# A change to a kernel

A Trainium2 kernel in Tile. Each change is traced through the code before it is run; then its result is given, and at the end why.

## The inputs

From the reference program:

~~~python
D_MODEL = 1024
BATCH = 1
SEQ = 1024
DEPTH = 1
N_Q_HEADS = 8
N_KV_HEADS = 2
HEAD_DIM = 64
WINDOW = 128
ATTN_BLOCK = WINDOW
ROPE_THETA = 10000.0
MLSTM_HEADS = 4
MLSTM_HEAD_DIM = 128
MLSTM_CHUNK = 64
CONV_WIDTH = 4
D_FF = -(-8 * D_MODEL // (3 * 256)) * 256
NORM_EPS = 1e-6
ATTN_Q_WIDTH = N_Q_HEADS * HEAD_DIM
ATTN_KV_WIDTH = N_KV_HEADS * HEAD_DIM
MLSTM_WIDTH = MLSTM_HEADS * MLSTM_HEAD_DIM
IN_SPLIT_SIZES = (ATTN_Q_WIDTH, ATTN_KV_WIDTH, ATTN_KV_WIDTH,
                  MLSTM_WIDTH, MLSTM_WIDTH, MLSTM_WIDTH, MLSTM_WIDTH,
                  MLSTM_HEADS, MLSTM_HEADS, D_MODEL, D_MODEL)
IN_WIDTH = sum(IN_SPLIT_SIZES)
RET_HEADS = 8
DSA_HEADS = 8
RET_WIDTH = RET_HEADS * HEAD_DIM
DSA_WIDTH = DSA_HEADS * HEAD_DIM
MIX_WIDTH = RET_WIDTH + DSA_WIDTH
IDX_HEADS = 8
IDX_DIM = 64
TOPK_MAX = 256
RET_CHUNK = 128
Q_BLOCK = 128
D_FF_2 = 2816
CONV_WIDTH_2 = 3
EPS = 1e-6
_drawn_inputs = setup_inputs
def setup_inputs(seed=0):
    out = dict(first_inputs(seed))
    for name, value in second_inputs(seed + 1).items():
        if name != "x":
            out[name + "_2"] = value
    return out
def setup_inputs(seed=0):
    import zlib
    import numpy as np
    out = dict(_drawn_inputs(seed))
    spreads = {}
    factors = {'conv_b': 8.0,
     'attn_sinks': 7.722,
     'mix_norm_post_2': 4.027,
     'ffn_norm_pre_2': 3.753,
     'ffn_norm_post_2': 5.511,
     'conv_b_2': 7.57}
    for name, (base, spread) in spreads.items():
        noise = np.random.default_rng([zlib.crc32(name.encode()), seed]).standard_normal(out[name].shape)
        drawn = base * np.exp(spread * noise) if base else spread * noise
        out[name] = __import__('jax').numpy.asarray(drawn.astype(out[name].dtype))
    for name, factor in factors.items():
        out[name] = (out[name] * factor).astype(out[name].dtype)
    return out
~~~

## The kernel

This version passes the check below. Parts that the changes do not touch are left out, as marked.

~~~python
import itertools
import math
from contextlib import ExitStack
import numpy as np
import concourse.bass as bass
from concourse import mybir
F32 = mybir.dt.float32
F32R = mybir.dt.float32r
BF16 = mybir.dt.bfloat16
I32 = mybir.dt.int32
AF = mybir.ActivationFunctionType
ALU = mybir.AluOpType
AX = mybir.AxisListType
P = 128
S = 1024
D = 1024
NT = S // P
KT = D // P
NF = 22
EPS = 1e-6
HALF = 512
# ... lines 22 to 26 left out
C_NORMW = C_CONVB + 8
C_GPREM = C_NORMW + 4
NCOLS = C_GPREM + 8
# ... lines 30 to 42 left out
def pipeline(n, stages):
    for step in range(n + len(stages) - 1):
        for k in reversed(range(len(stages))):
            if stages[k] and 0 <= step - k < n:
                stages[k](step - k)
class Steps:
    def __init__(self):
        self.now, self.due, self.quota = 0, {}, 0.0
    def at(self, lag, fn, early=False):
        self.due.setdefault((self.now + lag, early), []).append(fn)
    def run(self, early=False):
        for fn in self.due.pop((self.now, early), []):
            fn()
class Builder:
    def __init__(self, tc, I, out, dbg=None):
        self.tc, self.nc, self.I, self.out, self.dbg = tc, tc.nc, I, out, dbg or {}
    def pool(self, es, name, bufs=1, space=None):
        kw = dict(name=name, bufs=bufs, reuse_waits="tile")
        if space is not None:
            kw["space"] = space
        return es.enter_context(self.tc.tile_pool(**kw))
    def setup(self, es):
        nc = self.nc
        self.split_engine = nc.vector
        self.big = self.pool(es, "big", 3)
        self.wp = self.pool(es, "wp")
        self.cp = self.pool(es, "cp")
        self.rows = self.pool(es, "rows", 3)
        self.psp = es.enter_context(self.tc.tile_pool(name="psp", bufs=8, space=bass.MemoryType.PSUM))
        self.dram = es.enter_context(self.tc.tile_pool(name="dram", bufs=1, space=bass.MemoryType.DRAM))
        self.ident = self.cp.tile([P, P], F32, name="ident")
        nc.sync.dma_start(self.ident, self.I["ident"])
        self.cols = self.cp.tile([P, NCOLS], F32, name="cols")
        nc.sync.dma_start(self.cols, self.I["cols"])
        self.shift_f = self.cp.tile([P, KT], F32, name="shift_f")
        self.ones = self.cp.tile([P, P], F32, name="ones")
        nc.vector.memset(self.ones, 1.0)
        self.ccol = self.cp.tile([P, KT], F32, name="ccol")
# ... lines 81 to 86 stand in the diff
        return self.psp.tile([P, 512], F32, tag="pd", bufs=4, name="pd")
    def bigtile(self, shape, dt):
        return self.big.tile(shape, dt, tag="big", name="big")
    def weights(self, src, n=2048, dst=None):
        nc = self.nc
        raw = self.wp.tile([P, n], F32, tag="raw", bufs=1, name="raw")
        nc.sync.dma_start(raw, src)
        hi = dst([P, n]) if dst else self.wp.tile([P, n], F32R, tag="whi", bufs=2, name="whi")
        nc.scalar.activation(hi, raw, AF.Copy)
        lo = dst([P, n]) if dst else self.wp.tile([P, n], F32R, tag="wlo", bufs=2, name="wlo")
        self.split_engine.tensor_tensor(out=lo, in0=raw, in1=hi.bitcast(F32), op=ALU.subtract)
        return hi, lo
    def mm3(self, ps, lh, ll, rh, rl, start, stop):
        mm = self.nc.tensor.matmul
        mm(ps, lh, rh, start=start, stop=False)
        mm(ps, lh, rl, start=False, stop=False)
        mm(ps, ll, rh, start=False, stop=stop)
    def row(self, src):
        t = self.rows.tile([P, D], F32, tag="row", name="row")
        self.nc.sync.dma_start(t, src.partition_broadcast(P))
        return t
    def rstd(self, pool, ssum, n, width, eps=EPS):
        nc = self.nc
        v = pool.tile([P, width], F32, tag="rs_v", bufs=8, name="rs_v")
        nc.vector.tensor_scalar(v, ssum, 1.0 / n, eps, op0=ALU.mult, op1=ALU.add)
        r = pool.tile([P, width], F32, tag="rs_r", bufs=8, name="rs_r")
        nc.gpsimd.tensor_tensor(out=r, in0=v, in1=self.mhalf[:, :width], op=ALU.pow)
        return r
    def norm_rows(self, pool, x, xn, arow):
        nc = self.nc
        junk = pool.tile([P, D], BF16, tag="junk", bufs=1, name="junk")
        ss = pool.tile([P, 1], F32, tag="ss", bufs=8, name="ss")
        nc.scalar.activation(junk, x, AF.Square, accum_out=ss)
        r = self.rstd(pool, ss, D, 1)
        nc.vector.scalar_tensor_tensor(xn, x, r, arow, op0=ALU.mult, op1=ALU.mult)
    def transpose_split(self, x, c0, tbl, big, kt0, nkt, shift=None):
        nc = self.nc
        for g in range(0, nkt, 4):
# ... lines 125 to 128 left out
            src = ps[:, : n * P].rearrange("p (k t) -> p k t", k=n)
            hi = big[:, 0, kt0 + g : kt0 + g + n, tbl * P : (tbl + 1) * P]
# ... lines 131 to 139 left out
    def out_proj(self, pool, bigs, unit0, x_src, x_dst, grow, arow, shift, w0):
# ... lines 141 to 144 left out
        def part(u, w, tb):
# ... lines 146 to 148 left out
            junk = pool.tile([P, D], BF16, tag="junk", bufs=1, name="junk")
            nc.scalar.activation(junk[:, :256], ps[:, :256], AF.Square, accum_out=sss[:, tb, u : u + 1])
        def finish(tb):
            xin = pool.tile([P, D], F32, tag="xin", bufs=2, name="xin")
            nc.sync.dma_start(xin, x_src[tb * P : (tb + 1) * P, :])
            ss = pool.tile([P, 1], F32, tag="ss1", bufs=8, name="ss1")
# ... lines 155 to 159 left out
        def turn(tb):
            if tb % 4 == 0:
                nxt.append(self.bigtile([P, 2, KT, HALF], F32R))
            self.transpose_split(mix[:, tb, :], 0, tb % 4, nxt[-1], 0, KT, shift)
# ... lines 164 to 173 left out
    def ffn(self, pool, bigs, unit_gu, unit_dn, conv, x_src, x_dst, grow, arow):
        nc = self.nc
        acc = None
        nxt = []
        if True:
# ... lines 179 to 182 left out
                wh, wl = self.weights(self.I["wu"][unit_gu + f], dst=hid_tile if f == 0 else None)
# ... lines 184 to 221 left out
            def down(gs):
                nonlocal acc
                ws = [self.weights(self.I["wu"][unit_dn + g]) for g in gs]
                if acc is None:
                    acc = self.bigtile([P, NT, D], F32)
                for tb in range(NT):
                    tok = slice(tb * P, (tb + 1) * P)
# ... lines 229 to 245 left out
            def finish(tb):
                a = acc[:, tb, :]
                if arow is None:
                    if tb == 0:
                        nxt.append(self.bigtile([P, NT, D], F32))
                    xin = nxt[0][:, tb, :]
                else:
                    xin = pool.tile([P, D], F32, tag="xin", bufs=2, name="xin")
                nc.sync.dma_start(xin, x_src[tb * P : (tb + 1) * P, :])
                ss = pool.tile([P, 1], F32, tag="ss1", bufs=8, name="ss1")
                junk = pool.tile([P, D], BF16, tag="junk", bufs=1, name="junk")
# ... lines 257 to 259 left out
                nc.vector.scalar_tensor_tensor(xin, a, r, xin, op0=ALU.mult, op1=ALU.add)
                nc.sync.dma_start(x_dst[tb * P : (tb + 1) * P, :], xin)
                if arow is not None:
                    self.norm_rows(pool, xin, a, arow)
            def turn(tb):
                if tb % 4 == 0:
                    nxt.append(self.bigtile([P, 2, KT, HALF], F32R))
                self.transpose_split(acc[:, tb, :], 0, tb % 4, nxt[-1], 0, KT)
# ... lines 268 to 274 left out
                    gate_up(ready)
                    ready += 1
                if ready < NF and len(groups) == NF // 2 or ready < NF - 3:
                    gate_up(ready)
                    ready += 1
                down(gs)
            if arow is not None:
# ... lines 282 to 296 stand in the diff
        g = (R_GPOSTM, None, R_GPREF, R_GPOSTF)[j]
        c0 = D * (2 + j)
        acc = tile()
        nc.gpsimd.memset(acc, 0.0)
        nc.sync.dma_start(acc[0:1, :], self.I["b_ada"][:, c0 : c0 + D])
        raws = []
        for k in range(KT + 1):
            if k < KT:
                raws.append(tile())
                nc.sync.dma_start(raws[k], self.I["w_ada"][k * P : (k + 1) * P, c0 : c0 + D])
            if k:
                nc.vector.scalar_tensor_tensor(acc, raws[k - 1], self.ccol[:, k - 1 : k], acc, op0=ALU.mult, op1=ALU.add)
                yield
        if g is None:
            ps = self.pd()
            for k in range(KT):
                nc.tensor.matmul(ps[:, k : k + 1], acc[:, k * P : (k + 1) * P], self.ones[:, 0:1], start=True, stop=True)
            nc.scalar.activation(self.shift_f, ps[:, :KT], AF.Copy)
            return
        gv = tile()
        nc.sync.dma_start(gv[0:1, :], self.I["rowvecs"][g : g + 1, :])
        for c in range(2):
            cs = slice(c * 512, (c + 1) * 512)
            ps = self.pd()
            nc.tensor.matmul(ps, self.ones, acc[:, cs], start=True, stop=True)
# ... lines 322 to 372 stand in the diff
        for k in range(KT):
            w = slice(k * n, (k + 1) * n)
            self.mm3(ps[:, :n], big[:, 0, k, tok], big[:, 1, k, tok], wh[:, w], wl[:, w], k == 0, k == KT - 1)
        return ps
    def feat_major(self, bigs, h, wh, wl, j, n=256):
        ps = self.pd()
        for k in range(KT):
# ... lines 380 to 396 stand in the diff
            steps.at(lag, lambda i=i: piece(i), early=True)
        return w
    def t1k(self, name):
        return self.mx.tile([P, 256], F32, tag="t1k", bufs=self.rings[0], name=name)
    def t2k(self, name, dt=F32):
        return self.mx.tile([P, 512], dt, tag="t2k", bufs=self.rings[1], name=name)
    def rotate(self, src, heads, tb):
# ... lines 404 to 407 left out
        sv, av, bv = (x.rearrange("p (h d) -> p h d", d=64) for x in (src, a, b))
        nc.vector.tensor_tensor(out=av, in0=sv, in1=cos[:, None, :].to_broadcast([P, heads, 64]), op=ALU.mult)
        for o, i in ((0, 32), (32, 0)):
            nc.vector.tensor_tensor(
                out=bv[:, :, o : o + 32], in0=sv[:, :, i : i + 32],
                in1=sin[:, None, o : o + 32].to_broadcast([P, heads, 32]), op=ALU.mult)
        nc.gpsimd.tensor_tensor(out=a, in0=a, in1=b, op=ALU.add)
        return a
    def split_keys(self, k, st):
        nc = self.nc
        v = st.rearrange("p (h v e d) -> p h v e d", h=2, v=2, e=2)
        for h in range(2):
# ... lines 420 to 428 stand in the diff
            nc.scalar.activation(
                dst[:, :, tb * P : (tb + 1) * P], ps[:, h * 256 : (h + 1) * 256].rearrange("p (v t) -> p v t", t=P), AF.Copy)
    def split_heads(self, src):
        nc = self.nc
        st = self.t2k("qs", F32R)
        v = st.rearrange("p (h v d) -> p h v d", h=4, v=2)
        sv = src.rearrange("p (h d) -> p h d", d=64)
        nc.scalar.activation(v[:, :, 0, :], sv, AF.Copy)
        nc.gpsimd.tensor_tensor(out=v[:, :, 1, :], in0=sv, in1=v[:, :, 0, :].bitcast(F32), op=ALU.subtract)
        return st
    def stack_heads(self, st, dst):
        nc = self.nc
        ps = self.ps()
# ... lines 442 to 455 stand in the diff
            out=r, in0=pos[:, :, None].to_broadcast([P, NT, 32]), in1=inv[:, None, :].to_broadcast([P, NT, 32]), op=ALU.mult)
        for scale in (4096.0, 1.0):
            nc.vector.tensor_scalar(k, r, 1.0 / (2 * math.pi * scale), MAGIC, op0=ALU.mult, op1=ALU.add)
            nc.vector.tensor_scalar(k, k, MAGIC, None, op0=ALU.subtract)
            for piece in TWO_PI:
                nc.vector.scalar_tensor_tensor(r, k, -piece * scale, r, op0=ALU.mult, op1=ALU.add)
        cs = self.rows.tile([P, 2, NT, 64], F32, tag="row", name="cs1")
        cos, sin = cs[:, 0], cs[:, 1]
        lim = 3.1415925
        c = tmp.tile([P, NT, 32], F32, name="rc")
        nc.vector.tensor_scalar(c, r, math.pi / 2, None, op0=ALU.add)
        nc.vector.tensor_scalar(k, c, math.pi, -2 * math.pi, op0=ALU.is_gt, op1=ALU.mult)
        nc.vector.tensor_add(c, c, k)
        for t in (r, c):
            nc.vector.tensor_scalar(t, t, lim, -lim, op0=ALU.min, op1=ALU.max)
        nc.scalar.activation(sin[:, :, 32:64], r, AF.Sin)
        nc.scalar.activation(cos[:, :, 0:32], c, AF.Sin)
        nc.vector.tensor_copy(cos[:, :, 32:64], cos[:, :, 0:32])
        nc.vector.tensor_scalar(sin[:, :, 0:32], sin[:, :, 32:64], -1.0, None, op0=ALU.mult)
        self.cos, self.sin = cos, sin
    def swa_keys(self, steps, kt, va, gates):
        nc = self.nc
        def project(tb, ps):
            k = self.rotate(ps[:, :128], 2, tb)
            nc.scalar.activation(va[:, tb, :], ps[:, 128:256], AF.Copy)
# ... lines 481 to 487 stand in the diff
        sink, nsink = self.sinks[:, g * 4 : (g + 1) * 4], self.nsinks[:, g * 4 : (g + 1) * 4]
        def project(tb, ps):
            q = self.rotate(ps[:, :256], 4, tb)
            nk = 2 if tb else 1
            n = nk * P
            it = {}
            def split():
                it["q"] = self.split_heads(q)
            def turn():
                it["qt"] = self.t2k("qt", F32R)
                self.stack_heads(it["q"], it["qt"])
            def scores():
                keys = slice((tb + 1 - nk) * P, (tb + 1) * P)
# ... lines 501 to 503 left out
                for a in range(2):
                    s = self.t2k("sws")
                    it["s"].append(s)
# ... lines 507 to 517 left out
                es = self.mx.tile([P, 4], F32, tag="sw_es", bufs=3, name="sw_es")
# ... lines 519 to 540 left out
            def scale():
                den = it["den"]
                nc.vector.reciprocal(den, den)
                y = it["yn"] = self.t1k("y")
                nc.vector.tensor_tensor(
                    out=y.rearrange("p (h d) -> p h d", d=64), in0=it["y"][:, :256].rearrange("p (h d) -> p h d", d=64),
                    in1=den[:, :, None].to_broadcast([P, 4, 64]), op=ALU.mult)
# ... lines 548 to 576 left out
        nc.scalar.activation(e, e, AF.Exp, scale=-1.0)
# ... lines 578 to 583 left out
        nc.scalar.activation(e, e, AF.Ln, bias=1.0)
# ... lines 585 to 627 left out
        ps = self.ps()
# ... lines 629 to 634 left out
        big = self.bigtile([P, 8 * S], F32)
# ... lines 636 to 655 left out
        st = {"qk": qk, "tho": tho}
# ... lines 657 to 664 left out
    def mlstm_pair(self, steps, pool, p, st):
# ... lines 666 to 738 left out
        def finish(h, c):
# ... lines 740 to 748 left out
            def turn():
                for j in range(2):
                    nc.tensor.transpose(pys[j][:, c * P : (c + 1) * P], y[:, j * P : (j + 1) * P], self.ident)
                if c == 3:
                    for j in range(2):
                        yt = self.t2k("lnt")
                        hd = 2 * p + j
                        nc.vector.tensor_scalar(yt, pys[j], self.cols[:, C_NORMW + hd : C_NORMW + hd + 1], 0.5, op0=ALU.mult, op1=ALU.mult)
                        nc.sync.dma_start(self.ym[:, hd, h * HALF : (h + 1) * HALF], yt)
# ... lines 758 to 769 left out
        self.nc.scalar.activation(tg, ps, AF.Tanh, scale=0.5)
        self.nc.sync.dma_start(dst[:, 2 * u + j, h * HALF : (h + 1) * HALF], tg)
    def merge_load(self, dst, src, k):
        nc = self.nc
        raw = self.rows.tile([P, S], F32, tag="row", name="yraw")
# ... lines 775 to 777 left out
    def merge_unit(self, steps, out, u):
        nc = self.nc
        ts = {}
        def fetch(j, h):
            f, tok = 2 * u + j, slice(h * HALF, (h + 1) * HALF)
            ts[j, h] = []
            for b in range(2):
                tg = self.mx.tile([P, HALF], F32, tag=f"mtg{b}", bufs=3 - b, name="mtg")
                nc.sync.dma_start(tg, (self.tga, self.tgm)[b][:, f, tok])
                ts[j, h].append(tg)
        def part(j, h, b, ps):
# ... lines 789 to 792 left out
            if b == 0:
                if (j, h) != (1, 1):
                    steps.at(1, lambda: fetch(j + (h == 1), 1 - h), early=True)
                return
            f = 2 * u + j
            def add():
                nc.gpsimd.tensor_tensor(out=sm, in0=sm, in1=tg, op=ALU.add)
            def split():
                hi = out[h][:, 0, f, :]
                nc.scalar.activation(hi, sm, AF.Copy, scale=0.5)
                nc.vector.scalar_tensor_tensor(out[h][:, 1, f, :], sm, 0.5, hi.bitcast(F32), op0=ALU.mult, op1=ALU.subtract)
# ... lines 804 to 810 stand in the diff
        self.ym = self.dram.tile([P, 4, S], F32, name="ym_d")
        self.tga = self.dram.tile([P, KT, S], F32, name="tga_d")
        self.tgm = self.dram.tile([P, KT, S], F32, name="tgm_d")
# ... lines 814 to 820 stand in the diff
        bg = []
        def tick(body, pace=1.0):
            steps.run(early=True)
            steps.quota += pace
            while steps.quota >= 1:
                steps.quota -= 1
                if bg and next(bg[0], bg) is bg:
                    bg.pop(0)
            body()
            steps.run()
            steps.now += 1
# ... lines 832 to 848 stand in the diff
                    part = self.merge_unit(steps, out, u)
                    for j in range(2):
                        for h in range(2):
                            for b in range(2):
                                def body():
                                    ps = self.pd()
                                    tok = slice(h * HALF, (h + 1) * HALF)
                                    for k in range(4):
                                        c = slice(b * 1024 + k * 256 + j * P, b * 1024 + k * 256 + (j + 1) * P)
# ... lines 858 to 868 stand in the diff
                    else:
                        if u == 3:
                            p = int(name[4])
                            st, conv, values, ogate = self.mlstm_units(lambda: self.mls, p)
                        fn = values if u == 2 else ogate
                    for tb in range(NT):
                        tick(lambda: fn(tb, self.tok_major(bigs, tb, *w, n)), pace)
                else:
                    if name[:4] == "pair":
                        fn, pace = (lambda j, h, ps: conv(u, j, h, ps)), 0.38
                    else:
                        if u == 0:
                            self.mlstm_pair(steps, self.mls, p, st)
                        if (name, u) == ("gm", 3):
                            assert not bg
                            es2.close()
                            self.mx, self.rings = self.pool(es2, "mg"), (0, 2)
                            ys = [self.bigtile([P, 2, 4, S], F32R), self.mx.tile([P, 2, 4, S], F32R, name="ysplit")]
                            for k in range(4):
                                steps.at(k, lambda k=k: self.merge_load(ys[0], self.ya, k))
                                steps.at(4 + k, lambda k=k: self.merge_load(ys[1], self.ym, k))
                            out = [self.bigtile([P, 2, KT, HALF], F32R) for _ in range(2)]
                        fn, pace = (lambda j, h, ps: self.branch_gate((self.tga, self.tgm)[p], u, j, h, ps)), 0.38
                    for j in range(2):
                        for h in range(2):
                            ps = self.pd()
                            for half in range(2):
                                def body():
                                    for k in range(4 * half, 4 * half + 4):
                                        c = slice(k * 256 + j * P, k * 256 + (j + 1) * P)
                                        self.mm3(ps, w[0][:, c], w[1][:, c], bigs[h][:, 0, k, :], bigs[h][:, 1, k, :], k == 0, k == KT - 1)
                                    if half:
                                        fn(j, h, ps)
                                tick(body, pace)
                if (name, u) == ("pair0", 3):
                    es2.close()
                    self.mx, self.rings = self.pool(es2, "mls"), (3, 10)
                    self.mls = self.mx
                    bg += [self.ada_rest(j) for j in range(4)]
                w = w2
            while bg:
                if next(bg[0], bg) is bg:
                    bg.pop(0)
            while steps.due:
# ... lines 913 to 938 stand in the diff
        nc.sync.dma_start(cs, I["cossin2"])
        self.cos, self.sin = cs[:, 0], cs[:, 1]
        self.causal = pool.tile([P, P], F32, name="causal")
        nc.sync.dma_start(self.causal, I["causal"])
        self.upper = pool.tile([P, P], F32, name="upper")
        nc.sync.dma_start(self.upper, I["upper"])
        self.rtab = pool.tile([P, 16], F32, name="rtab")
        nc.sync.dma_start(self.rtab, I["rtab"])
    @staticmethod
    def chunks(n):
        return [(0, n)] if n <= 512 else [(0, n // 2), (n // 2, n // 2)]
    def index_unit(self, steps, kit):
        nc = self.nc
        def project(tb, ps):
            nc.scalar.activation(self.wabs[:, tb, :], ps[:, 128:136], AF.Abs, scale=(8 * 64) ** -0.5)
            nc.scalar.activation(self.wsgn[:, tb, :], ps[:, 128:136], AF.Sign)
            nc.scalar.activation(self.av[:, tb, :], ps[:, 136:200], AF.Copy)
# ... lines 956 to 962 stand in the diff
        def project(tb, ps):
            q = self.rotate(ps[:, :256], 4, tb)
            qt = next(qring)
            n = (tb + 1) * P
            box = []
            def scores(h):
                hd = 4 * u + h
                rl = self.rows.tile([P, S], F32, tag="row", name="rl")
                for c0, cn in self.chunks(n):
                    ps = self.pd()
                    for v in range(2):
                        nc.tensor.matmul(ps[:, :cn], qt[:, h * P : (h + 1) * P], kit[:, v, c0 : c0 + cn], start=v == 0, stop=v == 1)
                    nc.scalar.activation(rl[:, c0 : c0 + cn], ps[:, :cn], AF.Relu, scale=self.wabs[:, tb, hd : hd + 1])
# ... lines 976 to 983 left out
            steps.at(1, lambda: box.append(self.split_heads(q)), early=True)
            steps.at(2, lambda: self.stack_heads(box[0], qt), early=True)
# ... lines 986 to 988 left out
    def top_k(self, isc):
# ... lines 990 to 999 left out
        for i, tb in enumerate(tbs):
# ... lines 1001 to 1003 left out
        def count(f, i, op, out):
            w = (tbs[i] + 1) * P
            junk = self.mx.tile([P, S], BF16, tag="tk_junk", bufs=1, name="tk_junk")
            nc.vector.tensor_scalar(junk[:, :w], isc[tbs[i]], f[:, i : i + 1], 0.0, op0=op, op1=ALU.add, accum_out=out[:, i : i + 1])
        def signs(f, i):
            w = (tbs[i] + 1) * P
            junk = self.mx.tile([P, S], BF16, tag="tk_junka", bufs=1, name="tk_junka")
# ... lines 1011 to 1038 left out
        lo, hi, up = (tile(k, I32) for k in ("lo", "hi", "up"))
        lo, hi, ua = lo[:, a0:], hi[:, a0:], up[:, a0:]
        nc.vector.tensor_scalar(lo, ta, 0xFFFF, None, op0=ALU.bitwise_and)
        nc.vector.tensor_scalar(lo, lo, 1.0, None, op0=ALU.add)
        nc.vector.tensor_scalar(hi, ta, 16, 0xFFFF, op0=ALU.logical_shift_right, op1=ALU.bitwise_and)
# ... lines 1044 to 1046 left out
        nc.vector.scalar_tensor_tensor(ua, hi, 16, lo, op0=ALU.logical_shift_left, op1=ALU.bitwise_or)
# ... lines 1048 to 1060 left out
        for i, tb in reversed(list(enumerate(tbs))):
# ... lines 1062 to 1080 left out
        big = self.bigtile([P, 8 * S], F32)
# ... lines 1082 to 1088 left out
        def turn(v, dst, tb):
            ps = self.ps()
            for j in range(2):
                nc.tensor.transpose(ps[:, j * P : (j + 1) * P], v[:, j * P : (j + 1) * P], self.ident)
            nc.scalar.activation(dst[:, :, tb * P : (tb + 1) * P], ps[:, :256].rearrange("p (j t) -> p j t", j=2), AF.Copy)
# ... lines 1094 to 1180 left out
        for i, tb in enumerate((NT - 1 - k, k)):
# ... lines 1182 to 1187 left out
        pos, dens = {}, {}
        def start():
            for tb in tbs:
                pos[tb] = self.psp.tile([P, 512], F32, tag="py", bufs=1, name="py") if tb == tbs[0] else self.pd()
# ... lines 1192 to 1214 left out
        def turn(s, pts):
            for c, c0 in enumerate(range(0, NT + 1, 4)):
                m = min(4, NT + 1 - c0)
                ps = self.ps()
                for b in range(m):
                    nc.tensor.transpose(ps[:, b * P : (b + 1) * P], s[:, (c0 + b) * P : (c0 + b + 1) * P], self.ident)
                pt = self.t2k("dpt")
                if c == 1:
                    nc.vector.tensor_copy(pt[:, : m * P], ps[:, : m * P])
                else:
                    nc.scalar.activation(pt[:, : m * P], ps[:, : m * P], AF.Copy)
                pts.append(pt)
# ... lines 1227 to 1244 left out
    def block2_mixer(self, bigs):
        nc = self.nc
        ET = mybir.EngineType
        self.ret = self.dram.tile([P, 4, S], F32, name="ret_d")
        self.aq = self.dram.tile([S, 512], F32, name="aq_d")
        wu = lambda name, g=0: self.I["wu"][UNITS[name] + g]
        with ExitStack() as es:
# ... lines 1252 to 1263 left out
            self.kat = pool.tile([P, 2, S], F32R, name="kat")
# ... lines 1265 to 1279 left out
            for i, (name, g) in enumerate(units):
                tbs = range(2 if name == "iq" else 0, NT)
                m = len(tbs)
                if name == "kx":
                    fn = self.index_unit(steps, kit)
                elif name == "iq":
                    fn = self.index_scores(steps, g, kit, qring, isc)
                elif name == "aq":
                    fn = self.sparse_queries(g)
                else:
                    if name == "rq":
                        ret = self.retention_units(steps, g)
                    fn = ret[name]
                nxt = units[i + 1] if i + 1 < len(units) else ("wout2", 0)
                w2 = self.weights_later(steps, wu(*nxt), range(m - 4, m))
# ... lines 1295 to 1316 left out
            def ret_part(i, eng):
                h, kt = divmod(i, 4)
                raw = self.rows.tile([P, HALF], F32, tag="row", name="rraw")
                nc.sync.dma_start(raw, self.ret[:, kt, h * HALF : (h + 1) * HALF])
                hi = out[h][:, 0, kt, :]
                nc.scalar.activation(hi, raw, AF.Copy)
                eng.tensor_tensor(out=out[h][:, 1, kt, :], in0=raw, in1=hi.bitcast(F32), op=ALU.subtract)
            for k in range(NT // 2):
                head = self.sparse_pair(steps, k, qts, sring, isc, out)
                for h in range(8):
                    if h == 1 and k < NT // 2 - 1:
                        nxt = load(k + 1, 0)
                    if (k, h) == (0, 2):
                        w2 = self.weights_later(steps, wu("wout2", 1), range(4, 8))
                    steps.run(early=True)
                    head(h)
                    steps.run()
                    if k and h in (3, 5):
                        ret_part(2 * k - 2 + h // 5, nc.gpsimd)
                    steps.now += 1
# ... lines 1337 to 1339 left out
            while steps.due:
                steps.run(early=True)
                steps.run()
                steps.now += 1
        return out, (w, w2)
    def run(self):
        I = self.I
        vec = lambda i: self.row(I["rowvecs"][i : i + 1, :])
        mod = lambda i: self.row(self.modrow[i : i + 1, :])
        with ExitStack() as es:
            self.setup(es)
# ... lines 1351 to 1358 stand in the diff
                bigs = self.ffn(pool, bigs, UNITS["gu"], UNITS["dn"], False, x1, x2, mod(3), vec(R_MPRE2))
            bigs, w0 = self.block2_mixer(bigs)
            with ExitStack() as es2:
                pool = self.pool(es2, "of2")
                bigs = self.out_proj(pool, bigs, UNITS["wout2"], x2, x3, vec(R_MPOST2), vec(R_FPRE2), None, w0)
                self.ffn(pool, bigs, UNITS["gu2"], UNITS["dn2"], True, x3, self.out, vec(R_FPOST2), None)
INV_FREQ = (np.float64(10000.0) ** (-np.arange(32) / 32.0)).astype(np.float32)
def _unit(w, cols):
    w = w[:, cols]
    return np.ascontiguousarray(w.reshape(-1, P, w.shape[1]).transpose(1, 0, 2)).reshape(P, -1)
def _pairs(w, n, width=256):
    return [_unit(w, slice(i * width, (i + 1) * width)) for i in range(n)]
def _gate_up(g, u):
    return [_unit(np.concatenate([g[:, i * P : (i + 1) * P], u[:, i * P : (i + 1) * P]], 1), slice(None)) for i in range(NF)]
def _down(w):
    return [_unit(w[i * 256 : (i + 1) * 256], slice(None)) for i in range(NF // 2)]
def _unit_table():
    t, n = {}, 0
    for name, count in (("qa", 2), ("pair0", 4), ("pair1", 4), ("ga", 4), ("gm", 4), ("br", 4), ("wout", 4), ("gu", NF),
# ... lines 1378 to 1382 left out
UNITS = _unit_table()
def host_arrays(inp):
# ... lines 1385 to 1401 left out
    w2 = a["w_in_2"][0]
# ... lines 1403 to 1430 left out
    sel = np.zeros((36, 4, P), f)
    for h in range(4):
        sel[h, h] = sel[32 + h, h] = 1
# ... lines 1434 to 1443 left out
    pos = np.arange(P)[:, None]
# ... lines 1445 to 1465 left out
~~~

## The check

Each version is built for the chip and then run in the instruction-level simulator with its race detector on. The run must end, and the outputs must be finite and agree with the reference within bounds. A version can fail by a data race, a semaphore race, a deadlock, NaN or inf, wrong values, a read of memory that it has not written, or a refusal by the build. The simulator fills memory that was never written with NaN and refuses most reads of bytes that still belong to an earlier tile. Tile gives a tile its slot at its first write; tiles of one tag take their slots in the order in which the code first writes them, while other ready work may be reordered; a deadlock over slots is found when the kernel is built.

## Change 1, to the kernel above

~~~diff
--- before.py
+++ after.py
@@ -81,6 +81,8 @@
         nc.sync.dma_start(self.ccol, self.I["c"])
         self.mhalf = self.cp.tile([P, 8], F32, name="mhalf")
         nc.vector.memset(self.mhalf, -0.5)
+        self.zeros = self.cp.tile([P, 8], F32, name="zeros")
+        nc.vector.memset(self.zeros, 0.0)
     def ps(self):
         return self.psp.tile([P, 512], F32, tag="pa", bufs=3, name="pa")
     def pd(self):
@@ -282,15 +284,6 @@
                 turn(NT - 2)
                 turn(NT - 1)
         return nxt
-    def ada_part(self, acc, stage, c0):
-        nc = self.nc
-        n = acc.shape[1]
-        nc.gpsimd.memset(acc, 0.0)
-        nc.sync.dma_start(acc[0:1, :], self.I["b_ada"][:, c0 : c0 + n])
-        for k in range(KT):
-            raw = stage(k)
-            nc.sync.dma_start(raw, self.I["w_ada"][k * P : (k + 1) * P, c0 : c0 + n])
-            nc.vector.scalar_tensor_tensor(acc, raw, self.ccol[:, k : k + 1], acc, op0=ALU.mult, op1=ALU.add)
     def ada_rest(self, j):
         nc = self.nc
         tile = lambda: self.rows.tile([P, D], F32, tag="row", name="row")
@@ -322,51 +315,65 @@
             nc.vector.scalar_tensor_tensor(acc[0:1, cs], ps[0:1, :], 1.0 if j == 2 else 0.0, gv[0:1, cs], op0=ALU.add, op1=ALU.mult)
             yield
         nc.sync.dma_start(self.modrow[j : j + 1, :], acc[0:1, :])
-    def first_norm(self):
-        nc = self.nc
-        bigs = []
+    def first_norm(self, pool, gp):
+        nc, I = self.nc, self.I
         xt = self.bigtile([P, KT, S], F32)
         stg = [self.bigtile([P, 4, 2048], F32) for _ in range(2)]
-        with ExitStack() as es:
-            pool = self.pool(es, "n1")
-            acc = pool.tile([P, 2048], F32, name="ada_acc")
-            ss = pool.tile([P, NT], F32, name="n1_ss")
-            xs = []
-            for tb in range(NT):
-                xin = pool.tile([P, D], F32, tag="xin", bufs=4, name="xin")
-                nc.sync.dma_start(xin, self.I["x"][tb * P : (tb + 1) * P, :])
-                xs.append(xin)
-            self.ada_part(acc, lambda k: stg[k // 4][:, k % 4, :], 0)
-            def stat(tb):
-                junk = pool.tile([P, D], BF16, tag="junk", bufs=1, name="junk")
-                nc.scalar.activation(junk, xs[tb], AF.Square, accum_out=ss[:, tb : tb + 1])
-                r = self.rstd(pool, ss[:, tb : tb + 1], D, 1)
-                nc.scalar.activation(xs[tb], xs[tb], AF.Copy, scale=r)
-            def turn(tb):
-                for g in range(2):
-                    ps = self.ps()
-                    for k in range(4):
-                        kt = g * 4 + k
-                        nc.tensor.transpose(ps[:, k * P : (k + 1) * P], xs[tb][:, kt * P : (kt + 1) * P], self.ident)
-                    nc.scalar.activation(xt[:, g * 4 : g * 4 + 4, tb * P : (tb + 1) * P], ps.rearrange("p (k t) -> p k t", k=4), AF.Copy)
-            pipeline(NT, [stat, turn])
-            ps = self.pd()
-            for j in range(2 * KT):
-                nc.tensor.matmul(ps[:, j : j + 1], acc[:, j * P : (j + 1) * P], self.ones[:, 0:1], start=True, stop=True)
-            ab = pool.tile([P, 2, KT], F32, name="n1_ab")
-            nc.scalar.activation(ab[:, 1, :], ps[:, 0:KT], AF.Copy)
-            nc.vector.scalar_tensor_tensor(ab[:, 0, :], ps[:, KT : 2 * KT], 1.0, self.cols[:, C_GPREM : C_GPREM + KT], op0=ALU.add, op1=ALU.mult)
-            for h in range(2):
-                big = self.bigtile([P, 2, KT, HALF], F32R)
-                bigs.append(big)
-                for k in range(KT):
-                    src = xt[:, k, h * HALF : (h + 1) * HALF]
-                    nc.vector.tensor_scalar(src, src, ab[:, 0, k : k + 1], ab[:, 1, k : k + 1], op0=ALU.mult, op1=ALU.add)
-                    hi = big[:, 0, k, :]
-                    nc.scalar.activation(hi, src, AF.Copy)
-                    eng = nc.gpsimd if k % 3 == 2 else nc.vector
-                    eng.tensor_tensor(out=big[:, 1, k, :], in0=src, in1=hi.bitcast(F32), op=ALU.subtract)
-        return bigs
+        acc = pool.tile([P, 2048], F32, name="ada_acc")
+        ss = pool.tile([P, NT], F32, name="n1_ss")
+        eps = pool.tile([P, 1], F32, name="n1_eps")
+        nc.gpsimd.memset(eps, EPS)
+        nc.gpsimd.memset(acc, 0.0)
+        xs = []
+        ada = lambda k: nc.sync.dma_start(stg[k // 4][:, k % 4, :], I["w_ada"][k * P : (k + 1) * P, 0:2048])
+        for tb in range(NT):
+            xin = pool.tile([P, D], F32, tag="xin", bufs=6, name="xin")
+            nc.sync.dma_start(xin, I["x"][tb * P : (tb + 1) * P, :])
+            xs.append(xin)
+            if tb == 5:
+                self.load_rope(gp)
+                nc.sync.dma_start(acc[0:1, :], I["b_ada"][:, 0:2048])
+            if tb >= 5:
+                ada(tb - 5)
+        for k in range(3, KT):
+            ada(k)
+        def stat(tb):
+            junk = pool.tile([P, D], BF16, tag="junk", bufs=1, name="junk")
+            m = ss[:, tb : tb + 1]
+            nc.scalar.activation(junk, xs[tb], AF.Square, scale=D ** -0.5, accum_out=m)
+            nc.gpsimd.tensor_tensor(out=m, in0=m, in1=eps, op=ALU.add)
+            nc.gpsimd.tensor_tensor(out=m, in0=m, in1=self.mhalf[:, 0:1], op=ALU.pow)
+        def scale(tb):
+            nc.scalar.activation(xs[tb], xs[tb], AF.Copy, scale=ss[:, tb : tb + 1])
+        def turn(tb):
+            for g in range(2):
+                ps = self.ps()
+                for k in range(4):
+                    kt = g * 4 + k
+                    nc.tensor.transpose(ps[:, k * P : (k + 1) * P], xs[tb][:, kt * P : (kt + 1) * P], self.ident)
+                nc.scalar.activation(xt[:, g * 4 : g * 4 + 4, tb * P : (tb + 1) * P], ps.rearrange("p (k t) -> p k t", k=4), AF.Copy)
+        pipeline(NT, [stat, scale, turn])
+        self.rope_tables(pool)
+        for k in range(KT):
+            nc.vector.scalar_tensor_tensor(acc, stg[k // 4][:, k % 4, :], self.ccol[:, k : k + 1], acc, op0=ALU.mult, op1=ALU.add)
+        ps = self.pd()
+        for j in range(2 * KT):
+            nc.tensor.matmul(ps[:, j : j + 1], acc[:, j * P : (j + 1) * P], self.ones[:, 0:1], start=True, stop=True)
+        ab = gp.tile([P, 2, KT], F32, name="n1_ab")
+        nc.vector.tensor_copy(ab[:, 1, :], ps[:, 0:KT])
+        nc.vector.scalar_tensor_tensor(ab[:, 0, :], ps[:, KT : 2 * KT], 1.0, self.cols[:, C_GPREM : C_GPREM + KT], op0=ALU.add, op1=ALU.mult)
+        return xt, ab
+    def modulate(self, xt, ab, big, h, k):
+        nc = self.nc
+        src = xt[:, k, h * HALF : (h + 1) * HALF]
+        a, b = ab[:, 0, k : k + 1], ab[:, 1, k : k + 1]
+        if k % 2:
+            nc.vector.tensor_scalar(src, src, a, b, op0=ALU.mult, op1=ALU.add)
+        else:
+            nc.scalar.activation(src, src, AF.Identity, scale=a, bias=b)
+        hi = big[:, 0, k, :]
+        nc.scalar.activation(hi, src, AF.Copy)
+        nc.vector.tensor_tensor(out=big[:, 1, k, :], in0=src, in1=hi.bitcast(F32), op=ALU.subtract)
     def tok_major(self, bigs, tb, wh, wl, n):
         big, tok = bigs[tb // 4], slice(tb % 4 * P, (tb % 4 + 1) * P)
         ps = self.pd()
@@ -380,17 +387,17 @@
             w = slice(k * n + j * P, k * n + (j + 1) * P)
             self.mm3(ps, wh[:, w], wl[:, w], bigs[h][:, 0, k, :], bigs[h][:, 1, k, :], k == 0, k == KT - 1)
         return ps
-    def weights_later(self, steps, src, lags):
-        nc = self.nc
-        raw = self.wp.tile([P, 2048], F32, tag="raw", bufs=1, name="raw")
+    def weights_later(self, steps, src, lags, n=2048):
+        nc = self.nc
+        raw = self.wp.tile([P, n], F32, tag="raw", bufs=1, name="raw")
         nc.sync.dma_start(raw, src)
         w = []
-        n = 2048 // len(lags)
+        m = n // len(lags)
         def piece(i):
             if i == 0:
-                w.append(self.wp.tile([P, 2048], F32R, tag="whi", bufs=2, name="whi"))
-                w.append(self.wp.tile([P, 2048], F32R, tag="wlo", bufs=2, name="wlo"))
-            c = slice(i * n, (i + 1) * n)
+                w.append(self.wp.tile([P, n], F32R, tag="whi", bufs=2, name="whi"))
+                w.append(self.wp.tile([P, n], F32R, tag="wlo", bufs=2, name="wlo"))
+            c = slice(i * m, (i + 1) * m)
             nc.scalar.activation(w[0][:, c], raw[:, c], AF.Copy)
             nc.gpsimd.tensor_tensor(out=w[1][:, c], in0=raw[:, c], in1=w[0][:, c].bitcast(F32), op=ALU.subtract)
         for i, lag in enumerate(lags):
@@ -420,9 +427,8 @@
             sb = k[:, None, h * 64 : (h + 1) * 64].to_broadcast([P, 2, 64])
             nc.scalar.activation(v[:, h, 0], sb, AF.Copy)
             nc.gpsimd.tensor_tensor(out=v[:, h, 1], in0=sb, in1=v[:, h, 0].bitcast(F32), op=ALU.subtract)
-    def stack_keys(self, st, dsts, tb):
-        nc = self.nc
-        ps = self.ps()
+    def stack_keys(self, st, dsts, tb, ps):
+        nc = self.nc
         for i in range(4):
             nc.tensor.transpose(ps[:, i * P : (i + 1) * P], st[:, i * P : (i + 1) * P].bitcast(F32), self.ident)
         for h, dst in enumerate(dsts):
@@ -442,14 +448,16 @@
         for h in range(4):
             nc.tensor.transpose(ps[:, h * P : (h + 1) * P], st[:, h * P : (h + 1) * P].bitcast(F32), self.ident)
         nc.scalar.activation(dst, ps, AF.Copy)
+    def load_rope(self, pool):
+        self.posi = pool.tile([P, NT], I32, name="posi")
+        self.nc.sync.dma_start(self.posi, self.I["pos"])
+        self.inv = pool.tile([P, 32], F32, name="inv")
+        self.nc.sync.dma_start(self.inv, self.I["inv_freq"].partition_broadcast(P))
     def rope_tables(self, tmp):
         nc = self.nc
-        posi = tmp.tile([P, NT], I32, name="posi")
-        nc.sync.dma_start(posi, self.I["pos"])
         pos = tmp.tile([P, NT], F32, name="posf")
-        nc.vector.tensor_copy(pos, posi)
-        inv = tmp.tile([P, 32], F32, name="inv")
-        nc.sync.dma_start(inv, self.I["inv_freq"].partition_broadcast(P))
+        nc.vector.tensor_copy(pos, self.posi)
+        inv = self.inv
         r = tmp.tile([P, NT, 32], F32, name="rang")
         k = tmp.tile([P, NT, 32], F32, name="rk")
         nc.vector.tensor_tensor(
@@ -481,7 +489,7 @@
             nc.vector.tensor_tensor(out=gates[:, tb, :], in0=ps[:, 256:264], in1=self.bif, op=ALU.add)
             st = self.t2k("ks", F32R)
             steps.at(1, lambda: self.split_keys(k, st), early=True)
-            steps.at(2, lambda: self.stack_keys(st, [kt[:, h] for h in range(2)], tb), early=True)
+            steps.at(2, lambda: self.stack_keys(st, [kt[:, h] for h in range(2)], tb, self.pd()), early=True)
         return project
     def swa_unit(self, steps, g, kt, va):
         nc = self.nc
@@ -804,7 +812,7 @@
             add()
             steps.at(1, split)
         return part
-    def block1_mixer(self, bigs):
+    def block1_mixer(self):
         nc = self.nc
         ET = mybir.EngineType
         self.ya = self.dram.tile([P, 4, S], F32, name="ya_d")
@@ -814,7 +822,7 @@
         self.modrow = self.dram.tile([4, D], F32, name="modrow")
         wu = lambda name, i=0: self.I["wu"][UNITS[name] + i]
         steps = Steps()
-        seq = [("k0", 0), ("qa", 0), ("qa", 1)]
+        seq = [("qa", 0), ("qa", 1)]
         for p, gate in enumerate(("ga", "gm")):
             seq += [(f"pair{p}", w) for w in (3, 0, 1, 2)] + [(gate, u) for u in range(4)]
         seq += [("br", u) for u in range(4)]
@@ -832,17 +840,44 @@
         with ExitStack() as es:
             gp = self.pool(es, "gp")
             gates = gp.tile([P, NT, 8], F32, name="gates")
+            es.enter_context(self.tc.manual_schedule(engines={ET.PE, ET.DVE, ET.Activation, ET.Pool}))
             with ExitStack() as es2:
-                tmp = self.pool(es2, "swt")
-                self.load_block1_consts(gp, tmp)
-                self.rope_tables(tmp)
+                tmp = self.pool(es2, "n1")
+                xt, ab = self.first_norm(tmp, gp)
+                w = self.weights_later(steps, self.I["wu0"], range(4), KT * 264)
             es2 = ExitStack()
             self.mx, self.rings = self.pool(es2, "mx1"), (6, 10)
             swa = self.pool(es2, "swa")
             kt = swa.tile([P, 2, 2, S], F32R, name="swa_k")
             va = swa.tile([P, NT, P], F32, name="swa_v")
-            w = self.weights(self.I["wu0"], KT * 264)
-            es.enter_context(self.tc.manual_schedule(engines={ET.PE, ET.DVE, ET.Activation, ET.Pool}))
+            self.load_block1_consts(gp)
+            bigs = [self.bigtile([P, 2, KT, HALF], F32R) for _ in range(2)]
+            steps.run(early=True)
+            for i in range(4):
+                self.modulate(xt, ab, bigs[0], 0, i)
+            fn = self.swa_keys(steps, kt, va, gates)
+            for i in range(2 * KT):
+                h, k = divmod(i, KT)
+                if i % 2 == 0 and i < 6:
+                    steps.now += 1
+                    steps.run(early=True)
+                if i == 6:
+                    steps.now += 1
+                    w2 = self.weights_later(steps, wu("qa", 0), (3, 3, 3, 3))
+                if i + 4 < 2 * KT:
+                    self.modulate(xt, ab, bigs[(i + 4) // KT], *divmod(i + 4, KT))
+                if k == 0:
+                    pss = [self.pd() if h == 0 else self.psp.tile([P, 512], F32, tag="py", bufs=1, name="py") if q == 3 else self.ps() for q in range(4)]
+                for q in range(4):
+                    c, tok = slice(k * 264, (k + 1) * 264), slice(q * P, (q + 1) * P)
+                    self.mm3(pss[q][:, :264], bigs[h][:, 0, k, tok], bigs[h][:, 1, k, tok], w[0][:, c], w[1][:, c], k == 0, k == KT - 1)
+                if k == KT - 1:
+                    for q in range(4):
+                        fn(4 * h + q, pss[q])
+                if i in (10, 13, 15):
+                    steps.now += 1
+                    steps.run(early=True)
+            w = w2
             for i, (name, u) in enumerate(seq):
                 w2 = self.weights_later(steps, wu(*(seq[i + 1] if i + 1 < len(seq) else ("wout", 0))), range(4, 8))
                 if name == "br":
@@ -858,11 +893,9 @@
                                         self.mm3(ps, w[0][:, c], w[1][:, c], ys[b][:, 0, k, tok], ys[b][:, 1, k, tok], k == 0, k == 3)
                                     part(j, h, b, ps)
                                 tick(body, 0)
-                elif name in ("k0", "qa") or name[:4] == "pair" and u >= 2:
+                elif name == "qa" or name[:4] == "pair" and u >= 2:
                     n, pace = 256, 0.6
-                    if name == "k0":
-                        n, fn, pace = 264, self.swa_keys(steps, kt, va, gates), 0
-                    elif name == "qa":
+                    if name == "qa":
                         fn, pace = self.swa_unit(steps, u, kt, va), 1.4
                         if u == 0:
                             bg.append(self.mlstm_gates(gates, gp))
@@ -913,26 +946,26 @@
                 tick(lambda: None, 0)
             es2.close()
         return out, (w,)
-    def load_block1_consts(self, pool, tmp):
+    def load_block1_consts(self, pool):
         nc, I = self.nc, self.I
         self.bif = pool.tile([P, 8], F32, name="bif")
         nc.sync.dma_start(self.bif, I["b_if"].partition_broadcast(P))
         self.sinks = pool.tile([P, 8], F32, name="sinks")
         nc.sync.dma_start(self.sinks, I["sinks"].partition_broadcast(P))
-        self.nsinks = pool.tile([P, 8], F32, name="nsinks")
-        nc.vector.tensor_scalar(self.nsinks, self.sinks, -1.0, None, op0=ALU.mult)
         self.band = pool.tile([P, 256], F32, name="band")
         nc.sync.dma_start(self.band, I["band"])
-        sel = tmp.tile([36, 512], F32, name="sel")
-        nc.sync.dma_start(sel, I["sel"])
+        self.nsinks = pool.tile([P, 8], F32, name="nsinks")
+        nc.gpsimd.tensor_sub(self.nsinks, self.zeros, self.sinks)
+        self.identb = pool.tile([P, P], BF16, name="identb")
+        nc.gpsimd.tensor_copy(self.identb, self.ident)
         self.selr = pool.tile([36, 512], F32R, name="selr")
-        nc.vector.tensor_copy(self.selr, sel)
-        self.identb = pool.tile([P, P], BF16, name="identb")
-        nc.vector.tensor_copy(self.identb, self.ident)
-        lm = tmp.tile([P, P], F32, name="lmask_f")
-        nc.sync.dma_start(lm, I["lmask"])
         self.lmask = pool.tile([P, 512], BF16, name="lmask")
-        nc.vector.tensor_copy(self.lmask.rearrange("p (c l) -> p c l", c=4), lm[:, None, :].to_broadcast([P, 4, P]))
+        sel = self.t2k("sel")
+        nc.sync.dma_start(sel[0:36, :], I["sel"])
+        nc.gpsimd.tensor_copy(self.selr, sel[0:36, :])
+        lm = self.t2k("lmask_f")
+        nc.sync.dma_start(lm[:, :P], I["lmask"])
+        nc.gpsimd.tensor_copy(self.lmask.rearrange("p (c l) -> p c l", c=4), lm[:, None, :P].to_broadcast([P, 4, P]))
     def load_block2_consts(self, pool):
         nc, I = self.nc, self.I
         cs = self.rows.tile([P, 2, NT, 64], F32, tag="row", name="cs2")
@@ -956,7 +989,7 @@
             k = self.rotate(ps[:, :128], 2, tb)
             st = self.t2k("ks", F32R)
             steps.at(1, lambda: self.split_keys(k, st))
-            steps.at(2, lambda: self.stack_keys(st, (kit, self.kat), tb))
+            steps.at(2, lambda: self.stack_keys(st, (kit, self.kat), tb, self.ps()))
         return project
     def index_scores(self, steps, u, kit, qring, isc):
         nc = self.nc
@@ -1351,8 +1384,7 @@
             x1 = self.dram.tile([S, D], F32, name="x1_d")
             x2 = self.dram.tile([S, D], F32, name="x2_d")
             x3 = self.dram.tile([S, D], F32, name="x3_d")
-            bigs = self.first_norm()
-            bigs, w0 = self.block1_mixer(bigs)
+            bigs, w0 = self.block1_mixer()
             with ExitStack() as es2:
                 pool = self.pool(es2, "of1")
                 bigs = self.out_proj(pool, bigs, UNITS["wout"], I["x"], x1, mod(0), mod(2), self.shift_f, w0)
~~~

### Trace

1. Hunks in diff order.
 - `setup`: adds `self.zeros` [P, 8] in `cp`.
 - `ada_part` is removed; `first_norm(pool, gp)` is rewritten (tag `big`, `xin` with 6 slots, `ss`, `eps`, `acc`, `ab`); `modulate` is new.
 - `weights_later` gains a width `n`; `stack_keys` takes its PSUM tile from the caller.
 - `load_rope` is split from `rope_tables`; `swa_keys` stacks through `self.pd()`.
 - `block1_mixer` drops `k0` from `seq`, enters `manual_schedule` before the norm, and fuses modulation with the key projection, using tags `pd`, `pa` and `py`.
 - `load_block1_consts` stages in tag `t2k` and copies on Pool. `index_unit` passes `self.ps()`. `run` drops `first_norm`.

2. Names. `zeros` is memset in `setup` before `tensor_sub(self.nsinks, self.zeros, self.sinks)`. `posi` and `inv` are loaded at `tb == 5`, before `rope_tables(pool)`, and sit in `gp`, which outlives the norm. Both printed callers of `stack_keys` pass the fourth argument. The printed call of `ada_part` disappears with it. `eps` is written by Pool before `in1=eps`. Each has a writer before its reader.

3. Does `xin` with 6 slots for 8 tiles stall the sync queue for ever? The DMA of tile 6 waits for `turn(0)`, which needs `stat(0)`, `scale(0)`, `ident`, PSUM `pa` and `xt`. Tile 7 waits for `turn(1)` likewise. In the code `ada(1)` is behind tile 6, and `ada(2)` and later are behind both DMAs, but `manual_schedule` does not list SP, so nothing fixes that order, and their only reader is the `scalar_tensor_tensor` loop after the pipeline. No cycle.

4. Tag `big`, 3 slots: `stg[0]`, `stg[1]` and `xt` fill it. `bigs[0]` is first written by `modulate`, after the DVE loop has read `stg` for k = 0..7. Two slots are then free, and `xt` stays live through i = 11, where `modulate` is issued for index 15. The next printed `bigtile` users come in later units. This closes.

5. Norm values. `scale=D ** -0.5` is 1/32, so Square accumulates the sum of x²/1024, the mean. Pool adds 1e-6 and raises to -0.5; `scale(tb)` applies it one pipeline step later. The old form computed the same. The accumulation target is an F32 column. Pool touches only SBUF here, so the PSUM ban is not met. Pool-to-Pool order on `m` is a tracked dependency on one tile.

6. `ab`: the 16 one-column matmuls sum `acc` over partitions, with `b_ada` only in row 0 and the rest zeroed by `memset(acc, 0.0)`. DVE then reads PSUM as one input, with `cols` in SBUF as the other, which is legal by the Trainium skill's PSUM page (at most one PSUM tensor input). `ab` is in `gp`, so closing `n1` does not lose it.

7. `modulate`: even k uses ACT Identity with `scale=a, bias=b`, odd k uses DVE; both give src·a + b. The ScalarE page allows per-partition pointers for both operands, and DVE's two pointer scalars share fp32. The in-place update is element for element. `hi` is copied from the updated `src`, and the low part is the difference.

8. Weight steps. `weights_later(steps, wu0, range(4), 2112)` gives m = 528, due at 0, 1, 2, 3. The run before the loop issues piece 0 (k = 0, 1). At i = 0 `now` = 1 issues piece 1 (k = 2, 3); i = 2 issues piece 2 (k = 4, 5); i = 4 issues piece 3 (k = 6, 7). Is any k used before its piece? k = 2 first occurs at i = 2, after piece 1; k = 6 at i = 6, after piece 3. No.

9. At i = 6 `now` = 4 and the `qa` weights are set due at 7. Their `raw` has one slot, whose last readers are piece 3 at i = 4. At i = 7 `fn` runs for tb 0..3: splits due at 5, stacks at 6. i = 10 makes `now` 5 and splits; i = 13 makes it 6 and stacks; i = 15 calls `fn` for tb 4..7 at `now` = 6, then moves to 7 and runs the four `qa` pieces and four splits. Those stacks are due at 8: the first `tick` runs at 7, the second at 8. Nothing due is skipped, since no entry has key 4. `w = w2` holds filled tiles, the second slot of `whi` and `wlo`.

10. PSUM. For h = 0 four `pd` tiles hold four groups through i = 7. For h = 1 three `pa` and one `py` hold through i = 15. Each group has its own bank, so a `start` in one cannot clear another's bits. The stacks at i = 13 need `pd`: its four tiles were last read by `fn` at i = 7. Had they used `pa`, a full tag would have blocked them; `self.pd()` avoids that. After i = 15, `pa` and `py` are released by `fn`, before the `qa` units.

11. Tag `t1k`, 6 slots. Four `rotate` calls run back to back, and each `a` lives until its split. The allocation lines 404 to 407 are left out; if both `a` and `b` are from `t1k`, the order is a0 b0 a1 b1 a2 b2 a3 b3. Could a3 wait for a0, whose reader is issued at i = 10? Slots come from the free pool at first write, and b0 is free after Pool's add for tb 0, earlier in the code. Then a3 takes b0's slot and b3 takes b1's. Four live `a` plus temporaries fit in 6. A strict rotation would instead stop here, so this remains the point of least margin. Batch two at i = 15 finds a0..a3 released at i = 10.

12. Tag `t2k`, 10 slots: `sel` and `lm` are released after their Pool copies; four `ks` are written at i = 10 and read at i = 13; four more are written at i = 15. The Pool copies read only `sel[0:36, :]` and `lm[:, None, :P]`, both fully written by DMA. The F32R and BF16 outputs are SBUF conversions on Pool.

13. Reuse of `n1` by `mx1` and `swa`: the pools use `reuse_waits="tile"`, and every access to the `n1` tiles is earlier in the code than the new writes, so the waits point backwards. `n1` needs 8192 + 24576 + 2048 + 3072 bytes plus small tiles, about 38 KB. `mx1` with `swa` already takes 6144 + 20480 + 16384 + 4096 = 47104. Persistent growth is `zeros`, `posi`, `inv` and `ab`: 256 bytes. `wp` already had the 2112 width.

14. Fixed engine order: could it close a cycle? ACT's `va` copies at i = 7 wait for PE, whose operands were modulated by i = 3. PE at i = 15 needs index 15, modulated at i = 11. Every dependency points to an earlier line, so in-order queues cannot cycle except through slots, for most of which see steps 3, 4, 9, 10, 11 and 12.

15. Consumers: `mlstm_gates(gates, gp)` starts at `qa` 0, after all eight `gates` blocks are written at i = 7 and i = 15. Keys for tb 4..7 are stacked in the second tick, while the query for tb 4 is projected in the fifth. The rope tables keep one `row` slot, as before.

16. No fault was found. The riskiest new access is the run of four `rotate` calls on six `t1k` slots, closed by the add that frees `b` and by slots being taken from the free pool at first write. The forecast is a pass, with a slot deadlock as the main remaining risk.

Verdict before the run: it passes the check (chance of passing: 82 in 100).

### Result

The version passed the check.

## Why change 1 passed

A near version deadlocked:

~~~text
DeadlockException: Deadlock detected!
Tile raw_764 (needed by I-765, InstDMACopy from kernel.py::393) is waiting for a slot of tag 'raw' (without tag= or offset=, a tile's tag is its name) of pool 'wp' (bufs=1); all of that tag's slots are held by raw_480.
Tile pa_652 (needed by I-653, InstMatmult from kernel.py::434) is waiting for a slot of tag 'pa' (without tag= or offset=, a tile's tag is its name) of pool 'psp' (bufs=3); all of that tag's slots are held by pa_551, pa_552, pa_553.
If the tiles on a line above must be live at the same time, raise bufs= for their tag or give some of them another tag.
  line 1495, in kernel: with tile.TileContext(nc) as tc:
~~~

From that version to this one:

~~~diff
--- before.py
+++ after.py
@@ -428,7 +428,6 @@
             nc.scalar.activation(v[:, h, 0], sb, AF.Copy)
             nc.gpsimd.tensor_tensor(out=v[:, h, 1], in0=sb, in1=v[:, h, 0].bitcast(F32), op=ALU.subtract)
-    def stack_keys(self, st, dsts, tb):
-        nc = self.nc
-        ps = self.ps()
+    def stack_keys(self, st, dsts, tb, ps):
+        nc = self.nc
         for i in range(4):
             nc.tensor.transpose(ps[:, i * P : (i + 1) * P], st[:, i * P : (i + 1) * P].bitcast(F32), self.ident)
@@ -491,5 +490,5 @@
             st = self.t2k("ks", F32R)
             steps.at(1, lambda: self.split_keys(k, st), early=True)
-            steps.at(2, lambda: self.stack_keys(st, [kt[:, h] for h in range(2)], tb), early=True)
+            steps.at(2, lambda: self.stack_keys(st, [kt[:, h] for h in range(2)], tb, self.pd()), early=True)
         return project
     def swa_unit(self, steps, g, kt, va):
@@ -865,5 +864,5 @@
                 if i == 6:
                     steps.now += 1
-                    w2 = self.weights_later(steps, wu("qa", 0), (3, 3, 3, 4))
+                    w2 = self.weights_later(steps, wu("qa", 0), (3, 3, 3, 3))
                 if i + 4 < 2 * KT:
                     self.modulate(xt, ab, bigs[(i + 4) // KT], *divmod(i + 4, KT))
@@ -991,5 +990,5 @@
             st = self.t2k("ks", F32R)
             steps.at(1, lambda: self.split_keys(k, st))
-            steps.at(2, lambda: self.stack_keys(st, (kit, self.kat), tb))
+            steps.at(2, lambda: self.stack_keys(st, (kit, self.kat), tb, self.ps()))
         return project
     def index_scores(self, steps, u, kit, qring, isc):
~~~

The weakest place is the key stacking issued at i = 13, in the middle of the second half's accumulation. For h = 1, `pss` takes all three `pa` slots and `py`, and `fn` reads them only after the matmuls of i = 15.

`manual_schedule` fixes PE order, so the stacking transposes stand ahead of the matmuls of i = 14 and 15. The near version's `stack_keys` took `ps = self.ps()`. Its transpose therefore needed a fourth `pa` tile, whose release lay behind it on PE. The message says this: `pa_652`, needed by an `InstMatmult`, waits while `pa_551`, `pa_552` and `pa_553` hold the tag. The rule comes from the code and the message.

The passing call hands in `self.pd()`. The four `pd` tiles of h = 0 were last read by `fn` at i = 7, so they are free.

The `raw` line is likely a consequence: of the four `qa` pieces that release `raw_480`, the near version issues three at i = 15 and the last in the second tick, all behind the stuck work. The lag `(3, 3, 3, 4)` carried a separate fault, not run. Its last piece would fall due at 8, the second tick, while the first tick's body already reads columns 1536 to 2047 of `w`. `(3, 3, 3, 3)` writes every piece at 7.

On a chip. No chip run of this version is shown, and a pass in the simulator leaves that open.

The trace in hindsight. The forecast was right. Step 10 decided it: it found all three `pa` tiles held through i = 15 and said a stack on `pa` would have blocked, which is what the near version's message reports. Step 9 recounts correctly too: the four `qa` pieces run at `now` = 7, before the first tick.

Step 11 rested on left-out lines in `rotate` and on slots coming from a free pool. The pass settles that the six `t1k` slots build without deadlock, though not which slots are taken. It also settles the waits in steps 3, 4 and 12 for the build.

To carry over. When a fixed-order PE stream gets helper transposes inside an open accumulation, check that their PSUM tag has a slot whose last reader comes earlier, and that every lagged weight piece falls due before the first body that reads it.
